# A change to a kernel

A Trainium2 kernel in Tile for eight cores. Each change is traced through the code before it is run; then its result is given, and at the end why.

## The inputs

From the reference program:

~~~python
D_MODEL = 1024
BATCH = 1
SEQ = 512
DEPTH = 2
D_MIX = D_MODEL
CA = D_MIX // 2
A_GROUPS = 8
CONV_WIDTH = 31
CB = D_MIX // 2
GB = 4
DB = CB // GB
CHUNK = 128
N_HEADS = 16
HEAD_DIM = D_MIX // N_HEADS
Q_BLOCK = 128
D_FF = 2816
N_EVEN = (DEPTH + 1) // 2
N_ODD = DEPTH // 2
EPS = 1e-6
kernel_name = "hybrid_conv_gmlp_stickbreaking_macaron"
_drawn_inputs = setup_float32
def setup_float32(seed: int = 0) -> dict:
    key = jax.random.key(0)
    ks = iter(jax.random.split(key, 32))
    f32 = jnp.float32
    def nrm(shape, fan_in):
        return jax.random.normal(next(ks), shape, f32) * (fan_in ** -0.5)
    def gain(shape):
        return 1.0 + 0.02 * jax.random.normal(next(ks), shape, f32)
    def bias(shape, s=0.02):
        return s * jax.random.normal(next(ks), shape, f32)
    return {
        "x": jax.random.normal(next(ks), (BATCH, SEQ, D_MODEL), f32),
        "g_ffn1": gain((DEPTH, D_MODEL)),
        "w_ffn1_gate": nrm((DEPTH, D_MODEL, D_FF), D_MODEL),
        "w_ffn1_up": nrm((DEPTH, D_MODEL, D_FF), D_MODEL),
        "w_ffn1_down": nrm((DEPTH, D_FF, D_MODEL), D_FF),
        "g_mix": gain((DEPTH, D_MODEL)),
        "w_in_ab": nrm((N_EVEN, D_MODEL, 2 * CA + 2 * CB), D_MODEL),
        "conv_w": nrm((N_EVEN, CONV_WIDTH, CA), CONV_WIDTH),
        "conv_b": bias((N_EVEN, CA)),
        "ln_a_g": gain((N_EVEN, CA)),
        "ln_a_b": bias((N_EVEN, CA)),
        "ln_v_g": gain((N_EVEN, GB, DB)),
        "ln_v_b": bias((N_EVEN, GB, DB)),
        "sp_w": nrm((N_EVEN, GB, CHUNK, CHUNK), CHUNK),
        "sp_b": 1.0 + bias((N_EVEN, GB, CHUNK), 0.1),
        "w_out_ab": nrm((N_EVEN, CA + CB, D_MODEL), CA + CB),
        "w_qkv": nrm((N_ODD, D_MODEL, 3 * D_MIX), D_MODEL),
        "w_o": nrm((N_ODD, D_MIX, D_MODEL), D_MIX),
        "g_ffn2": gain((DEPTH, D_MODEL)),
        "w_ffn2_gate": nrm((DEPTH, D_MODEL, D_FF), D_MODEL),
        "w_ffn2_up": nrm((DEPTH, D_MODEL, D_FF), D_MODEL),
        "w_ffn2_down": nrm((DEPTH, D_FF, D_MODEL), D_FF),
        "g_final": gain((D_MODEL,)),
    }
def setup_float32(seed=0):
    import zlib
    import numpy as np
    out = dict(_drawn_inputs(seed))
    spreads = {}
    factors = {'g_ffn1': 4.817,
     'g_mix': 2.753,
     'conv_b': 3.974,
     'ln_a_g': 7.214,
     'ln_a_b': 7.502,
     'ln_v_g': 7.275,
     'ln_v_b': 7.749,
     'g_ffn2': 6.987,
     'g_final': 2.824}
    for name, (base, spread) in spreads.items():
        noise = np.random.default_rng([zlib.crc32(name.encode()), seed]).standard_normal(out[name].shape)
        drawn = base * np.exp(spread * noise) if base else spread * noise
        out[name] = __import__('jax').numpy.asarray(drawn.astype(out[name].dtype))
    for name, factor in factors.items():
        out[name] = (out[name] * factor).astype(out[name].dtype)
    return out
def setup_inputs():
    return {k: jnp.asarray(v).astype(jnp.bfloat16) for k, v in setup_float32(0).items()}
~~~

## The kernel

This version passes the check below.

~~~python
from concourse import mybir
import concourse.bass as bass
from concourse.masks import make_identity
G = [list(range(8))]
BF = mybir.dt.bfloat16
F32 = mybir.dt.float32
ACT = mybir.ActivationFunctionType
ALU = mybir.AluOpType
AX = mybir.AxisListType
EPS = 1e-6
ALL8 = ("core_a", "core_b", "hbm")
def input_shard_spec():
    spec = {}
    for n in ("ffn1", "ffn2"):
        spec[f"w_{n}_gate"] = (None, None, ALL8)
        spec[f"w_{n}_up"] = (None, None, ALL8)
        spec[f"w_{n}_down"] = (None, ALL8, None)
    spec["conv_w"] = (None, None, ALL8)
    spec["conv_b"] = (None, ALL8)
    spec["ln_a_g"] = (None, ALL8)
    spec["ln_a_b"] = (None, ALL8)
    spec["ln_v_g"] = (None, ("core_a", "core_b"), "hbm")
    spec["ln_v_b"] = (None, ("core_a", "core_b"), "hbm")
    spec["sp_w"] = (None, ("core_a", "core_b"), None, None)
    spec["sp_b"] = (None, ("core_a", "core_b"), None)
    spec["w_o"] = (None, ALL8, None)
    return spec
def kernel(tc, ins, outs):
    nc = tc.nc
    out = outs[0]
    from contextlib import ExitStack
    ctx = ExitStack()
    with ctx:
        const = ctx.enter_context(tc.sbuf_pool(name="const", bufs=1))
        wp = ctx.enter_context(tc.sbuf_pool(name="wp", bufs=1))
        hp = ctx.enter_context(tc.sbuf_pool(name="hp", bufs=2))
        work = ctx.enter_context(tc.sbuf_pool(name="work", bufs=2))
        psm = ctx.enter_context(tc.psum_pool(name="psm", bufs=6))
        pst = ctx.enter_context(tc.psum_pool(name="pst", bufs=2))
        pid = nc.sync.partition_id()
        E_ = mybir.EngineType
        ctx.enter_context(tc.manual_schedule(engines={E_.PE, E_.Activation, E_.DVE, E_.Pool, E_.SP}))
        W = {}
        flat = {}
        queue = []
        def later(o, i):
            queue.append((o, i))
        def ffn_weights(n, l):
            t = wp.tile([128, 8704], BF, name=f"w_{n}_{l}")
            flat[n, l] = t
            g = t[:, 0:2816].rearrange("p (k f) -> p k f", k=8)
            u = t[:, 2816:5632].rearrange("p (k f) -> p k f", k=8)
            d = t[:, 5632:8704].rearrange("p (k f) -> p k f", k=3)
            W[n, l] = (g, u, d)
            gs = ins[f"w_{n}_gate"][l].rearrange("(k p) f -> p k f", p=128)
            us = ins[f"w_{n}_up"][l].rearrange("(k p) f -> p k f", p=128)
            ds_ = ins[f"w_{n}_down"][l]
            for q in range(2):
                later(g[:, 4 * q:4 * q + 4], gs[:, 4 * q:4 * q + 4])
                later(u[:, 4 * q:4 * q + 4], us[:, 4 * q:4 * q + 4])
            for q in range(3):
                w = min(128, 352 - 128 * q)
                later(d[0:w, q], ds_[128 * q:128 * q + w])
        def issue(n=1, after=None):
            for _ in range(min(n, len(queue))):
                o, i = queue.pop(0)
                dma = nc.sync.dma_start(out=o, in_=i)
                if after is not None:
                    tc.add_manual_dep(dma.ins, after.ins.name, mybir.DependencyInfo(mybir.DependencyClass.Sync, mybir.DependencyReason.DATA), reason="pace loads")
        warm = const.tile([128, 1], F32, name="warm")
        nc.vector.memset(warm[:], 0.0)
        nc.scalar.activation(warm[:], warm[:], ACT.Silu)
        vrowa = const.tile([16, 128], BF, name="vrowa")
        nc.scalar.dma_start(out=vrowa[:], in_=ins["g_ffn1"][:, :].rearrange("l (k p) -> (l k) p", p=128))
        xt = [const.tile([128, 1024], BF, name=f"xt{i}") for i in range(4)]
        def load_x(i):
            nc.sync.dma_start(out=xt[i][:], in_=ins["x"][0, i * 128:(i + 1) * 128, :])
        load_x(0)
        load_x(1)
        ffn_weights("ffn1", 0)
        issue(4)
        load_x(2)
        load_x(3)
        issue(3)
        xrow = const.tile([64, 1024], BF, name="xrow")
        for c in range(2):
            nc.sync.dma_start(out=xrow[32 * c:32 * c + 32], in_=ins["x"][0, bass.ds(pid * 32 + 256 * c, 32), :])
        vrow = const.tile([64, 128], BF, name="vrow")
        nc.vector.memset(vrow[:], 0.0)
        nc.sync.dma_start(out=vrow[0:16], in_=ins["g_mix"][:, :].rearrange("l (k p) -> (l k) p", p=128))
        nc.sync.dma_start(out=vrow[16:32], in_=ins["g_ffn2"][:, :].rearrange("l (k p) -> (l k) p", p=128))
        nc.sync.dma_start(out=vrow[32:40], in_=ins["g_final"][:].rearrange("(k p) -> k p", p=128))
        nc.sync.dma_start(out=vrow[41:42, 0:64], in_=ins["ln_a_g"][:, :])
        nc.sync.dma_start(out=vrow[42:43, 0:64], in_=ins["ln_a_b"][:, :])
        nc.sync.dma_start(out=vrow[48:63, :], in_=ins["conv_w"][0, 0:30, :].rearrange("(k j) c -> k (j c)", j=2))
        nc.sync.dma_start(out=vrow[63:64, 0:64], in_=ins["conv_w"][0, 30:31, :])
        cbrow = const.tile([1, 64], BF, name="cbrow")
        nc.sync.dma_start(out=cbrow[:], in_=ins["conv_b"][:, :])
        spw = const.tile([128, 128], BF, name="spw")
        nc.sync.dma_start(out=spw[:], in_=ins["sp_w"][0, 0])
        spb = const.tile([1, 128], BF, name="spb")
        nc.sync.dma_start(out=spb[:], in_=ins["sp_b"][0])
        lvg = const.tile([128, 64], BF, name="lvg")
        lvb = const.tile([128, 64], BF, name="lvb")
        nc.sync.dma_start(out=lvg[:], in_=ins["ln_v_g"][0].to_broadcast([128, 64]))
        nc.sync.dma_start(out=lvb[:], in_=ins["ln_v_b"][0].to_broadcast([128, 64]))
        win = wp.tile([128, 8, 320], BF, name="win")
        wi = ins["w_in_ab"][0].rearrange("(k p) f -> p k f", p=128)
        sib = nc.s_assert_within(pid + 1 - (pid % 2) * 2, 0, 7)
        for j, off in enumerate((pid * 64, pid * 64 + 512, pid * 64 + 1024, pid * 64 + 1536, sib * 64 + 1536)):
            later(win[:, :, 64 * j:64 * j + 64], wi[:, :, bass.ds(off, 64)])
        wout = wp.tile([128, 1024], BF, name="wout")
        for j in range(2):
            later(wout[64 * j:64 * j + 64], ins["w_out_ab"][0, bass.ds(pid * 64 + 512 * j, 64), :])
        ffn_weights("ffn2", 0)
        ffn_weights("ffn1", 1)
        wqkv = wp.tile([128, 8, 384], BF, name="wqkv")
        wq = ins["w_qkv"][0].rearrange("(k p) f -> p k f", p=128)
        for j in range(3):
            later(wqkv[:, :, 128 * j:128 * j + 128], wq[:, :, bass.ds(pid * 128 + 1024 * j, 128)])
        wo = wp.tile([128, 1024], BF, name="wo")
        later(wo[:], ins["w_o"][0])
        ffn_weights("ffn2", 1)
        ones = const.tile([128, 128], BF, name="ones")
        nc.vector.memset(ones[:], 1.0)
        ident = const.tile([128, 128], BF, name="ident")
        make_identity(nc, ident[:])
        mhalf = const.tile([128, 2], F32, name="mhalf")
        nc.vector.memset(mhalf[:], -0.5)
        onesd = const.tile([128, 128], BF, name="onesd")
        nc.vector.memset(onesd[:], 1.0 / 1024.0)
        nones = const.tile([128, 128], BF, name="nones")
        nc.vector.memset(nones[:], -1.0)
        negm = const.tile([128, 128], BF, name="negm")
        nc.vector.memset(negm[:], 0.0)
        ntri = const.tile([128, 128], BF, name="ntri")
        identf = const.tile([32, 32], F32, name="identf")
        nc.vector.tensor_copy(out=identf[:], in_=ident[0:32, 0:32])
        apad = const.tile([128, 544], BF, name="apad")
        wps_ = psm.tile([128, 128], F32, name="mm", tag="mm")
        for i in range(22):
            nc.tensor.matmul(wps_[:], ones[:], ones[:], start=True, stop=True)
        veca = const.tile([128, 16], F32, name="veca")
        vps = pst.tile([128, 16], BF, name="st", tag="st")
        nc.tensor.transpose(vps[:], vrowa[:], ident[0:16, 0:16])
        nc.vector.tensor_copy(out=veca[:], in_=vps[:])
        for i in range(12):
            nc.tensor.matmul(wps_[:], ones[:], ones[:], start=True, stop=True)
        vec = const.tile([128, 64], F32, name="vec")
        gcol = {("ffn1", 0): veca[:, 0:8], ("ffn1", 1): veca[:, 8:16], ("mix", 0): vec[:, 0:8], ("mix", 1): vec[:, 8:16],
                ("ffn2", 0): vec[:, 16:24], ("ffn2", 1): vec[:, 24:32], "final": vec[:, 32:40]}
        lag, lab = vec[0:64, 41:42], vec[0:64, 42:43]
        dconv = const.tile([128, 16, 64], BF, name="dconv")
        wsT = const.tile([128, 128], BF, name="wsT")
        hT = [None, None]
        def first_norm(c):
            h = [hp.tile([128, 8, 4, 32], BF, name=f"h{c}{q}", tag=f"h{c}{q}") for q in range(2)]
            hT[c] = (h, None)
            dgs = []
            for j in range(2):
                x = xt[2 * c + j]
                rs = work.tile([128, 1], F32, name="rs0")
                if c == 0:
                    sq = work.tile([128, 1024], BF, name="sqx", bufs=1)
                    ss = work.tile([128, 1], F32, name="ss0")
                    nc.scalar.activation(sq[:], x[:], ACT.Square, accum_out=ss[:])
                    nc.vector.tensor_scalar(out=rs[:], in0=ss[:], scalar1=1.0 / 1024.0, scalar2=EPS, op0=ALU.mult, op1=ALU.add)
                else:
                    bst = work.tile([128, 2, 6], F32, name="bst0")
                    for i in range(2):
                        nc.vector.bn_stats(out=bst[:, i, :], in_=x[:, 512 * i:512 * i + 512])
                    mv = work.tile([128, 2], F32, name="bmv0")
                    nc.vector.bn_aggr(out=mv[:], in_=bst[:])
                    m2 = work.tile([128, 1], F32, name="m20")
                    nc.vector.scalar_tensor_tensor(out=m2[:], in0=mv[:, 0:1], scalar=mv[:, 0:1], in1=mv[:, 1:2], op0=ALU.mult, op1=ALU.add)
                    nc.vector.tensor_scalar_add(out=rs[:], in0=m2[:], scalar1=EPS)
                nc.gpsimd.tensor_tensor(out=rs[:], in0=rs[:], in1=mhalf[:, 0:1], op=ALU.pow)
                dgs.append(rs)
            yield
            g = gcol["ffn1", 0]
            for j in range(2):
                x = xt[2 * c + j]
                dg = work.tile([128, 128], BF, name="dg")
                nc.vector.tensor_scalar_mul(out=dg[:], in0=ident[:], scalar1=dgs[j][:])
                for q in range(2):
                    tp = psm.tile([128, 4, 128], F32, name="mm", tag="mm")
                    for k in range(4):
                        kk = 4 * q + k
                        nc.tensor.matmul(tp[:, k, :], x[:, kk * 128:(kk + 1) * 128], dg[:], start=(k == 0), stop=(k == 3), skip_group_check=True)
                    if q == 0:
                        nc.vector.tensor_tensor(out=h[q][:, 4 * j:4 * j + 4], in0=tp[:].rearrange("p k (r t) -> p r k t", t=32),
                                                in1=g[:, 0:4].unsqueeze(1).unsqueeze(3).to_broadcast([128, 4, 4, 32]), op=ALU.mult)
                    else:
                        for k in range(4):
                            nc.scalar.activation(h[q][:, 4 * j:4 * j + 4, k, :], tp[:, k, :].rearrange("p (r t) -> p r t", t=32), ACT.Copy, scale=g[:, 4 + k:5 + k])
                if j == 0:
                    yield
            yield
        xo = [const.tile([128, 8, 32], F32, name=f"xo{c}") for c in range(2)]
        def own_x():
            xps = psm.tile([128, 8, 64], BF, name="mm", tag="mm")
            for k in range(8):
                nc.tensor.transpose(xps[:, k, :], xrow[:, k * 128:(k + 1) * 128], ident[0:64, 0:64])
            for c in range(2):
                nc.vector.tensor_copy(out=xo[c][:], in_=xps[:, :, 32 * c:32 * c + 32])
        def more_constants():
            nc.gpsimd.memset(apad[:], 0.0)
            vps = pst.tile([128, 64], BF, name="st", tag="st")
            nc.tensor.transpose(vps[:], vrow[:], ident[0:64, 0:64])
            nc.vector.tensor_copy(out=vec[:], in_=vps[:])
            id2 = const.tile([128, 64], F32, name="id2")
            nc.vector.tensor_add(out=id2[:], in0=ident[:, 0:64], in1=ident[:, 64:128])
            nc.vector.tensor_scalar_mul(out=id2[:], in0=id2[:], scalar1=0.5)
            nc.gpsimd.tensor_tensor(out=dconv[:], in0=id2[:].unsqueeze(1).to_broadcast([128, 16, 64]),
                                    in1=vec[:, 48:64].unsqueeze(2).to_broadcast([128, 16, 64]), op=ALU.mult)
            wps = pst.tile([128, 128], BF, name="st", tag="st")
            nc.tensor.transpose(wps[:], spw[:], ident[:])
            nc.vector.tensor_copy(out=wsT[:], in_=wps[:])
            nc.gpsimd.affine_select(out=wsT[:], in_=wsT[:], compare_op=ALU.is_ge, fill=0.0, base=0,
                                    pattern=[[1, 128]], channel_multiplier=-1)
            nc.gpsimd.affine_select(out=ntri[:], in_=nones[:], compare_op=ALU.is_ge, fill=0.0, base=0,
                                    pattern=[[-1, 128]], channel_multiplier=1)
            nc.gpsimd.affine_select(out=negm[:], in_=negm[:], compare_op=ALU.is_gt, fill=-30000.0, base=0,
                                    pattern=[[1, 128]], channel_multiplier=-1)
        ownr = [None, None]
        def preload(func):
            nc.scalar.activation(warm[:], warm[:], func)
        def rhs_of(h, k):
            return h[k // 4][:, :, k % 4, :]
        def norm_steps(c, stage_recv, scale, gkey, own_r, on_pe):
            x = xo[c]
            g = gcol[gkey]
            final = gkey == "final"
            sqs = []
            state = {}
            if final:
                rows = pst.tile([32, 1024], BF, name="st", tag="st")
            else:
                h = [hp.tile([128, 8, 4, 32], BF, name=f"h{c}{q}", tag=f"h{c}{q}") for q in range(2)]
                r = hp.tile([128, 8, 32], F32, name=f"r{c}", tag=f"r{c}")
            def piece(q):
                xq = x[:, 4 * q:4 * q + 4, :]
                if on_pe:
                    ps = psm.tile([128, 128], F32, name="mm", tag="mm")
                    for R in range(8):
                        nc.tensor.matmul(ps[:], ident[:], stage_recv[q][:, R, :], start=(R == 0), stop=(R == 7))
                    red = ps[:].rearrange("p (m t) -> p m t", t=32)
                else:
                    rt = work.tile([128, 4, 32], F32, name=f"red{c}")
                    nc.vector.tensor_reduce(out=rt[:].rearrange("p m t -> p (m t)"), in_=stage_recv[q][:].rearrange("p r f -> p f r"), axis=AX.X, op=ALU.add)
                    red = rt[:]
                if own_r is None:
                    nc.vector.scalar_tensor_tensor(out=xq, in0=red, scalar=scale, in1=xq, op0=ALU.mult, op1=ALU.add)
                else:
                    rr = work.tile([128, 4, 32], F32, name=f"rr{c}")
                    nc.vector.scalar_tensor_tensor(out=rr[:], in0=red, scalar=scale, in1=own_r.unsqueeze(1).to_broadcast([128, 4, 32]), op0=ALU.mult, op1=ALU.mult)
                    nc.vector.tensor_tensor(out=xq, in0=rr[:], in1=xq, op=ALU.add)
                xg = work.tile([128, 4, 32], BF, name=f"xg{c}")
                nc.vector.tensor_tensor(out=xg[:], in0=xq, in1=g[:, 4 * q:4 * q + 4].unsqueeze(2).to_broadcast([128, 4, 32]), op=ALU.mult)
                sq = work.tile([128, 4, 32], BF, name=f"sq{c}")
                nc.scalar.activation(sq[:], xq, ACT.Square)
                sqs.append(sq)
                if final:
                    for k in range(4):
                        nc.tensor.transpose(rows[:, (4 * q + k) * 128:(4 * q + k + 1) * 128], xg[:, k, :], ident[:])
                    return
                with tc.collective(replica_groups=G, shared_outs=[h[q][:]], sems=1, stream=f"ag{c}{q}") as cc:
                    inc = cc.remote_dma_broadcast_einops(h[q][:].rearrange("p r m t -> p r (m t)"), xg[:].rearrange("p m t -> p (m t)"),
                                                         remote_sem=cc.sems[0], repeat="R P F -> S P R F")
                    cc.wait_inc(cc.sems[0], inc, acquire=[h[q][:]])
            def stats():
                sps = pst.tile([32, 1], F32, name="st", tag="st")
                for k in range(8):
                    nc.tensor.matmul(sps[:], sqs[k // 4][:, k % 4, :], onesd[:, 0:1], start=(k == 0), stop=(k == 7))
                ms = work.tile([32, 1], F32, name=f"ms{c}")
                nc.vector.tensor_scalar_add(out=ms[:], in0=sps[:], scalar1=EPS)
                nc.gpsimd.tensor_tensor(out=ms[:], in0=ms[:], in1=mhalf[0:32, 0:1], op=ALU.pow)
                state["ms"] = ms
            def gather_rms():
                rps = pst.tile([128, 32], F32, name="st", tag="st")
                nc.tensor.matmul(rps[:], state["ms"][:].to_broadcast([32, 128]), identf[:], start=True, stop=True)
                rs = hp.tile([128, 32], F32, name=f"rsend{c}", tag=f"rsend{c}")
                nc.scalar.copy(out=rs[:], in_=rps[:])
                with tc.collective(replica_groups=G, shared_outs=[r[:]], sems=1, stream=f"rms{c}") as cc:
                    inc = cc.remote_dma_broadcast_einops(r[:], rs[:], remote_sem=cc.sems[0], repeat="R P F -> S P R F")
                    cc.wait_inc(cc.sems[0], inc, acquire=[r[:]])
                hT[c] = (h, r[:].rearrange("p r t -> p (r t)"))
                ownr[c] = rs[:]
            def gather_rows():
                y = work.tile([32, 1024], BF, name=f"y{c}")
                nc.scalar.activation(y[:, 0:512], rows[:, 0:512], ACT.Copy, scale=state["ms"][:])
                nc.vector.tensor_scalar_mul(out=y[:, 512:1024], in0=rows[:, 512:1024], scalar1=state["ms"][:])
                every = flat[("ffn1", "ffn2")[c], 0][0:32, 0:8192].rearrange("p (r f) -> p r f", r=8)
                with tc.collective(replica_groups=G, shared_outs=[every], sems=1, stream=f"fin{c}") as cc:
                    inc = cc.remote_dma_broadcast_einops(every, y[:], remote_sem=cc.sems[0], repeat="R P F -> S P R F")
                    cc.wait_inc(cc.sems[0], inc, acquire=[every])
                nc.sync.dma_start(out=out[0, 256 * c:256 * c + 256, :].rearrange("(r p) f -> p r f", p=32), in_=every)
            return [lambda: piece(0), lambda: piece(1), stats, gather_rows if final else gather_rms]
        def project_out(c, lhs, rhs, nk, recvs, dve=False):
            for q in range(2):
                stage = hp.tile([128, 8, 4, 32], BF, name=f"stage{c}{q}", tag=f"stage{c}{q}", bufs=1)
                for m2 in range(2):
                    ps = psm.tile([128, 2, 256], F32, name="mm", tag="mm")
                    for k in range(nk):
                        for mm in range(2):
                            m = 4 * q + 2 * m2 + mm
                            last = nc.tensor.matmul(ps[:, mm, :], lhs(k, m), rhs(k), start=(k == 0 and mm == 0), stop=(k == nk - 1), skip_group_check=True)
                    o = stage[:, :, 2 * m2:2 * m2 + 2, :].rearrange("p s m t -> p m s t")
                    i = ps[:].rearrange("p m (s t) -> p m s t", t=32)
                    if dve and m2 == 1:
                        nc.vector.tensor_copy(out=o, in_=i)
                    else:
                        nc.scalar.copy(out=o, in_=i)
                    if m2 == 0:
                        yield last
                recv = hp.tile([128, 8, 128], BF, name=f"recv{c}{q}", tag=f"recv{c}{q}", bufs=1)
                with tc.collective(replica_groups=G, shared_outs=[recv[:]], sems=1, stream=f"rs{c}{q}") as cc:
                    inc = cc.remote_dma_broadcast_einops(recv[:], stage[:].rearrange("p s m t -> p s (m t)"), remote_sem=cc.sems[0], rearrange="R P S F -> S P R F")
                    cc.wait_inc(cc.sems[0], inc, acquire=[recv[:]])
                recvs.append(recv)
                yield last
        def ffn(c, key, recvs):
            wg, wu, wd = W[key]
            acts = [None] * 3
            pss = {}
            sgs = {}
            def width(m):
                return 128 if m < 2 else 96
            for kind, m in (("g", 0), ("g", 1), ("u", 0), ("g", 2), ("u", 1), ("u", 2)):
                h, r = hT[c]
                mw = width(m)
                w = wg if kind == "g" else wu
                ps = psm.tile([128, 256], F32, name="mm", tag="mm")
                for k in range(8):
                    last = nc.tensor.matmul(ps[0:mw], w[:, k, m * 128:m * 128 + mw], rhs_of(h, k), start=(k == 0), stop=(k == 7))
                if kind == "g":
                    sg = work.tile([128, 256], F32, name=f"sg{c}{m}", bufs=1)
                    if r is None:
                        nc.scalar.activation(sg[0:mw], ps[0:mw], ACT.Silu)
                    else:
                        gn = work.tile([128, 256], F32, name="gn")
                        nc.vector.tensor_tensor(out=gn[0:mw], in0=ps[0:mw], in1=r[0:mw], op=ALU.mult)
                        nc.scalar.activation(sg[0:mw], gn[0:mw], ACT.Silu)
                    sgs[m] = sg
                else:
                    a = work.tile([128, 256], BF, name=f"act{c}{m}", bufs=1)
                    nc.vector.tensor_tensor(out=a[0:mw], in0=sgs[m][0:mw], in1=ps[0:mw], op=ALU.mult)
                    acts[m] = a
                yield last
            yield from project_out(c, lambda k, m: wd[0:width(k), k, m * 128:(m + 1) * 128], lambda k: acts[k][0:width(k)], 3, recvs)
        def token_major(ps, r, c):
            sb = work.tile([128, 256], BF, name=f"tmaj{c}")
            nc.vector.tensor_tensor(out=sb[:], in0=ps[:], in1=r, op=ALU.mult)
            tp = pst.tile([128, 2, 128], BF, name="st", tag="st")
            for j in range(2):
                nc.tensor.transpose(tp[:, j, :], sb[:, j * 128:(j + 1) * 128], ident[:])
            return tp
        def project_in(w, h):
            ps = psm.tile([128, 256], F32, name="mm", tag="mm")
            mw = w.shape[2]
            for k in range(8):
                last = nc.tensor.matmul(ps[0:mw], w[:, k, :], rhs_of(h, k), start=(k == 0), stop=(k == 7))
            return ps, last
        def conv_mixer(c, recvs):
            h, r = hT[c]
            c0 = 30 + 256 * c
            vg, last = project_in(win[:, :, 0:128], h)
            gn = work.tile([64, 256], F32, name="gnc")
            nc.vector.scalar_tensor_tensor(out=gn[:], in0=vg[64:128, :], scalar=0.5, in1=r[64:128], op0=ALU.mult, op1=ALU.mult)
            th = work.tile([64, 256], F32, name="th")
            nc.scalar.activation(th[:], gn[:], ACT.Tanh)
            val = work.tile([64, 256], F32, name="val")
            nc.vector.tensor_tensor(out=val[:], in0=vg[0:64, :], in1=r[0:64], op=ALU.mult)
            yield last
            vps, last = project_in(win[:, :, 192:320], h)
            nc.vector.scalar_tensor_tensor(out=apad[0:64, c0:c0 + 256], in0=th[:], scalar=1.0, in1=val[:], op0=ALU.add, op1=ALU.mult)
            nc.vector.scalar_tensor_tensor(out=apad[64:128, c0 - 1:c0 + 255], in0=th[:], scalar=1.0, in1=val[:], op0=ALU.add, op1=ALU.mult)
            sb = work.tile([128, 256], BF, name="tmaj")
            nc.vector.tensor_tensor(out=sb[:], in0=vps[:], in1=r, op=ALU.mult)
            yield last
            ups = psm.tile([128, 256], F32, name="mm", tag="mm")
            for k in range(8):
                last = nc.tensor.matmul(ups[64:128, :], win[:, k, 128:192], rhs_of(h, k), start=(k == 0), stop=(k == 7))
            us = work.tile([128, 256], F32, name="us")
            nc.vector.tensor_tensor(out=us[64:128], in0=ups[64:128], in1=r[64:128], op=ALU.mult)
            yield last
            y = psm.tile([128, 2, 64], F32, name="mm", tag="mm")
            for j in range(2):
                for kk in range(16):
                    t0 = 2 * kk + 256 * c + 128 * j
                    nc.tensor.matmul(y[:, j, :], apad[:, t0:t0 + 128], dconv[:, kk, :], start=(j == 0 and kk == 0), stop=False, skip_group_check=True)
                last = nc.tensor.matmul(y[:, j, :], ones[0:1, :], cbrow[:], start=False, stop=True, skip_group_check=True)
            sts = work.tile([128, 2, 6], F32, name="sts")
            for j in range(2):
                nc.vector.bn_stats(out=sts[:, j, :], in_=y[:, j, :])
            stg = hp.tile([128, 8, 2, 6], F32, name=f"stg{c}", tag=f"stg{c}")
            with tc.collective(replica_groups=G, shared_outs=[stg[:]], sems=1, stream=f"st{c}") as cc:
                inc = cc.remote_dma_broadcast_einops(stg[:].rearrange("p r j s -> p r (j s)"), sts[:].rearrange("p j s -> p (j s)"), remote_sem=cc.sems[0], repeat="R P F -> S P R F")
                cc.wait_inc(cc.sems[0], inc, acquire=[stg[:]])
            yield last
            tp = pst.tile([128, 2, 128], BF, name="st", tag="st")
            for j in range(2):
                nc.tensor.transpose(tp[:, j, :], sb[:, j * 128:(j + 1) * 128], ident[:])
            st = work.tile([128, 2, 6], F32, name="bst")
            mv = work.tile([128, 2, 2], F32, name="bmv")
            for j in range(2):
                nc.vector.bn_stats(out=st[:, j], in_=tp[:, j, :])
            for j in range(2):
                nc.vector.bn_aggr(out=mv[:, j], in_=st[:, j])
            vr = work.tile([128, 2], F32, name="vr")
            nc.vector.tensor_scalar_add(out=vr[:], in0=mv[:, :, 1], scalar1=EPS)
            nc.gpsimd.tensor_tensor(out=vr[:], in0=vr[:], in1=mhalf[:], op=ALU.pow)
            vb = work.tile([128, 2, 64], BF, name="vbf")
            for j in range(2):
                vn = work.tile([128, 64], F32, name=f"vn{j}")
                nc.vector.scalar_tensor_tensor(out=vn[:], in0=tp[:, j, 0:64], scalar=mv[:, j, 0:1], in1=lvg[:], op0=ALU.subtract, op1=ALU.mult)
                nc.vector.scalar_tensor_tensor(out=vb[:, j], in0=vn[:], scalar=vr[:, j:j + 1], in1=lvb[:], op0=ALU.mult, op1=ALU.add)
            yield last
            spp = psm.tile([128, 256], F32, name="mm", tag="mm")
            for j in range(2):
                nc.tensor.matmul(spp[64:128, j * 128:(j + 1) * 128], vb[:, j], wsT[:], start=(j == 0), stop=False, skip_group_check=True)
                last = nc.tensor.matmul(spp[64:128, j * 128:(j + 1) * 128], ones[0:1, 0:64], spb[:], start=False, stop=True, skip_group_check=True)
            ab = work.tile([128, 256], BF, name=f"ab{c}", bufs=1)
            nc.vector.tensor_tensor(out=ab[64:128], in0=us[64:128], in1=spp[64:128], op=ALU.mult)
            yield last
            mva = work.tile([128, 2, 2], F32, name="mva")
            for j in range(2):
                nc.vector.bn_aggr(out=mva[:, j], in_=stg[:, :, j, :])
            rn = work.tile([128, 2], F32, name="rn")
            nc.vector.tensor_scalar_add(out=rn[:], in0=mva[:, :, 1], scalar1=EPS)
            nc.gpsimd.tensor_tensor(out=rn[:], in0=rn[:], in1=mhalf[:], op=ALU.pow)
            an = work.tile([128, 2, 64], BF, name="an")
            for j in range(2):
                nc.vector.tensor_scalar(out=an[:, j], in0=y[:, j, :], scalar1=mva[:, j, 0:1], scalar2=rn[:, j:j + 1], op0=ALU.subtract, op1=ALU.mult)
            at = pst.tile([64, 2, 128], BF, name="st", tag="st")
            for j in range(2):
                last = nc.tensor.transpose(at[:, j, :], an[:, j], ident[:])
            nc.scalar.activation(ab[0:64], at[:].rearrange("p j t -> p (j t)"), ACT.Silu, bias=lab, scale=lag)
            yield last
            yield from project_out(c, lambda k, m: wout[:, m * 128:(m + 1) * 128], lambda k: ab[:], 1, recvs, dve=True)
        kT = const.tile([128, 512], BF, name="kT")
        vS = const.tile([128, 4, 128], BF, name="vS")
        def attention(c, recvs):
            h, r = hT[c]
            ps, last = project_in(wqkv[:, :, 128:256], h)
            nc.vector.tensor_tensor(out=kT[:, 256 * c:256 * c + 256], in0=ps[:], in1=r, op=ALU.mult)
            yield last
            qT = work.tile([128, 256], BF, name="qT")
            ps, last = project_in(wqkv[:, :, 0:128], h)
            nc.vector.scalar_tensor_tensor(out=qT[:], in0=ps[:], scalar=0.125, in1=r, op0=ALU.mult, op1=ALU.mult)
            yield last
            ps, last = project_in(wqkv[:, :, 256:384], h)
            sb = work.tile([128, 256], BF, name="tmaj")
            nc.vector.tensor_tensor(out=sb[:], in0=ps[:], in1=r, op=ALU.mult)
            yield last
            nb = 2 * c + 2
            lo = [128 if i == nb - 1 else 0 for i in range(nb)]
            sp = {}
            aa = {}
            def logits(hd, i2):
                p0 = 64 * hd
                t = psm.tile([128, 2, 256], F32, name="mm", tag="mm")
                for i in (2 * i2, 2 * i2 + 1):
                    zz = t[:, i % 2, :]
                    nc.tensor.matmul(zz[:, lo[i]:256], kT[p0:p0 + 64, i * 128:(i + 1) * 128], qT[p0:p0 + 64, lo[i]:256],
                                     start=(i % 2 == 0), stop=False, skip_group_check=True)
                    if i >= nb - 2:
                        d0 = 0 if i == nb - 2 else 128
                        nc.tensor.matmul(zz[:, d0:d0 + 128], ident[:], negm[:], start=False, stop=False, skip_group_check=True)
                return t
            for hd in range(2):
                for i2 in reversed(range(nb // 2)):
                    t = logits(hd, i2)
                    s = work.tile([128, 2, 256], BF, name=f"sp{hd}{i2}", bufs=1)
                    for i in (2 * i2 + 1, 2 * i2):
                        if i == nb - 1 or i == nb - 2:
                            nc.scalar.activation(s[:, i % 2, lo[i]:256], t[:, i % 2, lo[i]:256], ACT.Softplus)
                        sp[i, hd] = s[:, i % 2, :]
                    if i2 != nb // 2 - 1:
                        nc.scalar.activation(s[:], t[:], ACT.Softplus)
                if hd == 0:
                    tp = pst.tile([128, 2, 128], BF, name="st", tag="st")
                    for j in range(2):
                        nc.tensor.transpose(tp[:, j, :], sb[:, j * 128:(j + 1) * 128], ident[:])
                    nc.vector.tensor_copy(out=vS[:, 2 * c:2 * c + 2, :], in_=tp[:])
                else:
                    preload(ACT.Exp)
                yield last
            for hd in range(2):
                for i2 in reversed(range(nb // 2)):
                    t = logits(hd, i2)
                    a = work.tile([128, 2, 256], BF, name=f"at{hd}{i2}", bufs=1)
                    for i in (2 * i2 + 1, 2 * i2):
                        for j in range(i, nb):
                            last = nc.tensor.matmul(t[:, i % 2, lo[j]:256], (ntri if j == i else nones)[:], sp[j, hd][:, lo[j]:256],
                                                    start=False, stop=(j == nb - 1), skip_group_check=True)
                        if i == nb - 1 or i == nb - 2:
                            nc.scalar.activation(a[:, i % 2, lo[i]:256], t[:, i % 2, lo[i]:256], ACT.Exp)
                        aa[i, hd] = a[:, i % 2, :]
                    if i2 != nb // 2 - 1:
                        nc.scalar.activation(a[:], t[:], ACT.Exp)
                if hd == 1:
                    preload(ACT.Softplus if c == 0 else ACT.Silu)
                yield last
            ops_ = psm.tile([128, 256], F32, name="mm", tag="mm")
            for hd in range(2):
                p0 = 64 * hd
                for i in range(nb):
                    last = nc.tensor.matmul(ops_[p0:p0 + 64, lo[i]:256], vS[:, i, p0:p0 + 64], aa[i, hd][:, lo[i]:256], start=(i == 0), stop=(i == nb - 1), skip_group_check=True)
            oT = work.tile([128, 256], BF, name="oT")
            nc.vector.tensor_copy(out=oT[:], in_=ops_[:])
            yield last
            yield from project_out(c, lambda k, m: wo[:, m * 128:(m + 1) * 128], lambda k: oT[:], 1, recvs, dve=True)
        stages = [
            (lambda c, rv: ffn(c, ("ffn1", 0), rv), 0.5, ("mix", 0)),
            (conv_mixer, 1.0, ("ffn2", 0)),
            (lambda c, rv: ffn(c, ("ffn2", 0), rv), 0.5, ("ffn1", 1)),
            (lambda c, rv: ffn(c, ("ffn1", 1), rv), 0.5, ("mix", 1)),
            (attention, 1.0, ("ffn2", 1)),
            (lambda c, rv: ffn(c, ("ffn2", 1), rv), 0.5, "final"),
        ]
        steps = [None, None]
        norms = [[], []]
        lastmm = [None]
        def half(c):
            for st, (fn, scale, gkey) in enumerate(stages):
                recvs = []
                own = None
                it = fn(c, recvs)
                for last in it:
                    if own is None and st in (0, 2, 3, 5):
                        own = ownr[c]
                    if len(recvs) == 2:
                        norms[c].extend(norm_steps(c, recvs, scale, gkey, own, (st, c) in ((0, 1), (1, 0), (3, 1), (4, 0), (5, 1))))
                    lastmm[0] = last
                    yield
        steps = [half(0), half(1)]
        def run(script):
            for ch in script:
                if ch in "AB":
                    next(steps["AB".index(ch)])
                elif ch in "ab":
                    norms["ab".index(ch)].pop(0)()
                elif ch == "L":
                    issue(1, lastmm[0])
        prep = first_norm(0)
        for _ in prep:
            pass
        prep = first_norm(1)
        run("A")
        next(prep)
        run("AAAL")
        next(prep)
        run("AAL")
        next(prep)
        run("AL")
        own_x()
        run("AL")
        more_constants()
        run("ALA")
        run("aBLBaBLBLBaLBaBLBBLB")
        ffn_a = "bALAbALAAbAALbALAA"
        ffn_b = ffn_a.replace("A", "B").replace("b", "a")
        run("AbAbALbALbBBABALBAALAAABBaBBaBBBaa")
        run(ffn_a)
        run(ffn_b)
        run(ffn_a)
        run(ffn_b)
        preload(ACT.Softplus)
        run("AbAbAbAAbBBAABAAAAABBaaBBaaBBBBB")
        run(ffn_a)
        run(ffn_b)
        run("bbbb")
~~~

## The check

Each version is built for the chip and then run in the instruction-level simulator with its race detector on. The run must end, and the outputs must be finite and agree with the reference within bounds. A version can fail by a data race, a semaphore race, a deadlock, NaN or inf, wrong values, a read of memory that it has not written, or a refusal by the build. The simulator fills memory that was never written with NaN and refuses most reads of bytes that still belong to an earlier tile. Tile gives a tile its slot at its first write; tiles of one tag take their slots in the order in which the code first writes them, while other ready work may be reordered; a deadlock over slots is found when the kernel is built. The race detector takes semaphore waits and drains, with what follows from them, as order. Queue order serves between TensorE's matmuls and transposes, except in the row-tile case below; on another engine it does not order a compute instruction's write after an earlier compute instruction's read, whatever the distance. It also counts as data races, when nothing orders them, two engines on one PSUM bank and 32-partition quadrant, reads included; two matmuls from different row tiles of one tiling mode into one bank and quadrant; and two Pool instructions in which different Q7 cores both read or both write the same 16 partitions, the cores being counted from each operand's start partition. A wait on an engine's compute instruction covers its earlier compute instructions. Most reads of SBUF or PSUM bytes last written under another tensor's name are refused, padding included.

## Change 1, to the kernel above

~~~diff
--- before.py
+++ after.py
@@ -117,7 +117,8 @@
         wqkv = wp.tile([128, 8, 384], BF, name="wqkv")
         wq = ins["w_qkv"][0].rearrange("(k p) f -> p k f", p=128)
         for j in range(3):
-            later(wqkv[:, :, 128 * j:128 * j + 128], wq[:, :, bass.ds(pid * 128 + 1024 * j, 128)])
+            for q in range(2):
+                later(wqkv[:, 4 * q:4 * q + 4, 128 * j:128 * j + 128], wq[:, 4 * q:4 * q + 4, bass.ds(pid * 128 + 1024 * j, 128)])
         wo = wp.tile([128, 1024], BF, name="wo")
         later(wo[:], ins["w_o"][0])
         ffn_weights("ffn2", 1)
@@ -234,7 +235,7 @@
             sqs = []
             state = {}
             if final:
-                rows = pst.tile([32, 1024], BF, name="st", tag="st")
+                xgs = []
             else:
                 h = [hp.tile([128, 8, 4, 32], BF, name=f"h{c}{q}", tag=f"h{c}{q}") for q in range(2)]
                 r = hp.tile([128, 8, 32], F32, name=f"r{c}", tag=f"r{c}")
@@ -258,11 +259,13 @@
                 xg = work.tile([128, 4, 32], BF, name=f"xg{c}")
                 nc.vector.tensor_tensor(out=xg[:], in0=xq, in1=g[:, 4 * q:4 * q + 4].unsqueeze(2).to_broadcast([128, 4, 32]), op=ALU.mult)
                 sq = work.tile([128, 4, 32], BF, name=f"sq{c}")
-                nc.scalar.activation(sq[:], xq, ACT.Square)
+                if on_pe:
+                    nc.vector.tensor_tensor(out=sq[:], in0=xq, in1=xq, op=ALU.mult)
+                else:
+                    nc.scalar.activation(sq[:], xq, ACT.Square)
                 sqs.append(sq)
                 if final:
-                    for k in range(4):
-                        nc.tensor.transpose(rows[:, (4 * q + k) * 128:(4 * q + k + 1) * 128], xg[:, k, :], ident[:])
+                    xgs.append(xg)
                     return
                 with tc.collective(replica_groups=G, shared_outs=[h[q][:]], sems=1, stream=f"ag{c}{q}") as cc:
                     inc = cc.remote_dma_broadcast_einops(h[q][:].rearrange("p r m t -> p r (m t)"), xg[:].rearrange("p m t -> p (m t)"),
@@ -276,11 +279,20 @@
                 nc.vector.tensor_scalar_add(out=ms[:], in0=sps[:], scalar1=EPS)
                 nc.gpsimd.tensor_tensor(out=ms[:], in0=ms[:], in1=mhalf[0:32, 0:1], op=ALU.pow)
                 state["ms"] = ms
+                if final:
+                    for q in range(2):
+                        rows = psm.tile([32, 512], BF, name="mm", tag="mm")
+                        for k in range(4):
+                            nc.tensor.transpose(rows[:, k * 128:(k + 1) * 128], xgs[q][:, k, :], ident[:])
+                        state[q] = rows
             def gather_rms():
                 rps = pst.tile([128, 32], F32, name="st", tag="st")
                 nc.tensor.matmul(rps[:], state["ms"][:].to_broadcast([32, 128]), identf[:], start=True, stop=True)
                 rs = hp.tile([128, 32], F32, name=f"rsend{c}", tag=f"rsend{c}")
-                nc.scalar.copy(out=rs[:], in_=rps[:])
+                if on_pe:
+                    nc.vector.tensor_copy(out=rs[:], in_=rps[:])
+                else:
+                    nc.scalar.copy(out=rs[:], in_=rps[:])
                 with tc.collective(replica_groups=G, shared_outs=[r[:]], sems=1, stream=f"rms{c}") as cc:
                     inc = cc.remote_dma_broadcast_einops(r[:], rs[:], remote_sem=cc.sems[0], repeat="R P F -> S P R F")
                     cc.wait_inc(cc.sems[0], inc, acquire=[r[:]])
@@ -288,8 +300,8 @@
                 ownr[c] = rs[:]
             def gather_rows():
                 y = work.tile([32, 1024], BF, name=f"y{c}")
-                nc.scalar.activation(y[:, 0:512], rows[:, 0:512], ACT.Copy, scale=state["ms"][:])
-                nc.vector.tensor_scalar_mul(out=y[:, 512:1024], in0=rows[:, 512:1024], scalar1=state["ms"][:])
+                nc.scalar.activation(y[:, 0:512], state[0][:], ACT.Copy, scale=state["ms"][:])
+                nc.vector.tensor_scalar_mul(out=y[:, 512:1024], in0=state[1][:], scalar1=state["ms"][:])
                 every = flat[("ffn1", "ffn2")[c], 0][0:32, 0:8192].rearrange("p (r f) -> p r f", r=8)
                 with tc.collective(replica_groups=G, shared_outs=[every], sems=1, stream=f"fin{c}") as cc:
                     inc = cc.remote_dma_broadcast_einops(every, y[:], remote_sem=cc.sems[0], repeat="R P F -> S P R F")
@@ -307,7 +319,7 @@
                             last = nc.tensor.matmul(ps[:, mm, :], lhs(k, m), rhs(k), start=(k == 0 and mm == 0), stop=(k == nk - 1), skip_group_check=True)
                     o = stage[:, :, 2 * m2:2 * m2 + 2, :].rearrange("p s m t -> p m s t")
                     i = ps[:].rearrange("p m (s t) -> p m s t", t=32)
-                    if dve and m2 == 1:
+                    if dve == 2 or dve and m2 == 1:
                         nc.vector.tensor_copy(out=o, in_=i)
                     else:
                         nc.scalar.copy(out=o, in_=i)
@@ -384,12 +396,32 @@
             us = work.tile([128, 256], F32, name="us")
             nc.vector.tensor_tensor(out=us[64:128], in0=ups[64:128], in1=r[64:128], op=ALU.mult)
             yield last
+            tp = pst.tile([128, 2, 128], BF, name="st", tag="st")
+            for j in range(2):
+                nc.tensor.transpose(tp[:, j, :], sb[:, j * 128:(j + 1) * 128], ident[:])
+            st = work.tile([128, 2, 6], F32, name="bst")
+            mv = work.tile([128, 2, 2], F32, name="bmv")
+            for j in range(2):
+                nc.vector.bn_stats(out=st[:, j], in_=tp[:, j, :])
+            for j in range(2):
+                nc.vector.bn_aggr(out=mv[:, j], in_=st[:, j])
+            vr = work.tile([128, 2], F32, name="vr")
+            nc.vector.tensor_scalar_add(out=vr[:], in0=mv[:, :, 1], scalar1=EPS)
+            nc.gpsimd.tensor_tensor(out=vr[:], in0=vr[:], in1=mhalf[:], op=ALU.pow)
+            vb = work.tile([128, 2, 64], BF, name="vbf")
+            for j in range(2):
+                vn = work.tile([128, 64], F32, name=f"vn{j}")
+                nc.vector.scalar_tensor_tensor(out=vn[:], in0=tp[:, j, 0:64], scalar=mv[:, j, 0:1], in1=lvg[:], op0=ALU.subtract, op1=ALU.mult)
+                nc.vector.scalar_tensor_tensor(out=vb[:, j], in0=vn[:], scalar=vr[:, j:j + 1], in1=lvb[:], op0=ALU.mult, op1=ALU.add)
+            yield last
             y = psm.tile([128, 2, 64], F32, name="mm", tag="mm")
             for j in range(2):
                 for kk in range(16):
                     t0 = 2 * kk + 256 * c + 128 * j
                     nc.tensor.matmul(y[:, j, :], apad[:, t0:t0 + 128], dconv[:, kk, :], start=(j == 0 and kk == 0), stop=False, skip_group_check=True)
                 last = nc.tensor.matmul(y[:, j, :], ones[0:1, :], cbrow[:], start=False, stop=True, skip_group_check=True)
+                if j == 0:
+                    yield last
             sts = work.tile([128, 2, 6], F32, name="sts")
             for j in range(2):
                 nc.vector.bn_stats(out=sts[:, j, :], in_=y[:, j, :])
@@ -397,24 +429,6 @@
             with tc.collective(replica_groups=G, shared_outs=[stg[:]], sems=1, stream=f"st{c}") as cc:
                 inc = cc.remote_dma_broadcast_einops(stg[:].rearrange("p r j s -> p r (j s)"), sts[:].rearrange("p j s -> p (j s)"), remote_sem=cc.sems[0], repeat="R P F -> S P R F")
                 cc.wait_inc(cc.sems[0], inc, acquire=[stg[:]])
-            yield last
-            tp = pst.tile([128, 2, 128], BF, name="st", tag="st")
-            for j in range(2):
-                nc.tensor.transpose(tp[:, j, :], sb[:, j * 128:(j + 1) * 128], ident[:])
-            st = work.tile([128, 2, 6], F32, name="bst")
-            mv = work.tile([128, 2, 2], F32, name="bmv")
-            for j in range(2):
-                nc.vector.bn_stats(out=st[:, j], in_=tp[:, j, :])
-            for j in range(2):
-                nc.vector.bn_aggr(out=mv[:, j], in_=st[:, j])
-            vr = work.tile([128, 2], F32, name="vr")
-            nc.vector.tensor_scalar_add(out=vr[:], in0=mv[:, :, 1], scalar1=EPS)
-            nc.gpsimd.tensor_tensor(out=vr[:], in0=vr[:], in1=mhalf[:], op=ALU.pow)
-            vb = work.tile([128, 2, 64], BF, name="vbf")
-            for j in range(2):
-                vn = work.tile([128, 64], F32, name=f"vn{j}")
-                nc.vector.scalar_tensor_tensor(out=vn[:], in0=tp[:, j, 0:64], scalar=mv[:, j, 0:1], in1=lvg[:], op0=ALU.subtract, op1=ALU.mult)
-                nc.vector.scalar_tensor_tensor(out=vb[:, j], in0=vn[:], scalar=vr[:, j:j + 1], in1=lvb[:], op0=ALU.mult, op1=ALU.add)
             yield last
             spp = psm.tile([128, 256], F32, name="mm", tag="mm")
             for j in range(2):
@@ -484,7 +498,8 @@
                         nc.tensor.transpose(tp[:, j, :], sb[:, j * 128:(j + 1) * 128], ident[:])
                     nc.vector.tensor_copy(out=vS[:, 2 * c:2 * c + 2, :], in_=tp[:])
                 else:
-                    preload(ACT.Exp)
+                    if c == 1:
+                        preload(ACT.Exp)
                 yield last
             for hd in range(2):
                 for i2 in reversed(range(nb // 2)):
@@ -499,8 +514,8 @@
                         aa[i, hd] = a[:, i % 2, :]
                     if i2 != nb // 2 - 1:
                         nc.scalar.activation(a[:], t[:], ACT.Exp)
-                if hd == 1:
-                    preload(ACT.Softplus if c == 0 else ACT.Silu)
+                if hd == 1 and c == 1:
+                    preload(ACT.Silu)
                 yield last
             ops_ = psm.tile([128, 256], F32, name="mm", tag="mm")
             for hd in range(2):
@@ -510,7 +525,7 @@
             oT = work.tile([128, 256], BF, name="oT")
             nc.vector.tensor_copy(out=oT[:], in_=ops_[:])
             yield last
-            yield from project_out(c, lambda k, m: wo[:, m * 128:(m + 1) * 128], lambda k: oT[:], 1, recvs, dve=True)
+            yield from project_out(c, lambda k, m: wo[:, m * 128:(m + 1) * 128], lambda k: oT[:], 1, recvs, dve=2 - c)
         stages = [
             (lambda c, rv: ffn(c, ("ffn1", 0), rv), 0.5, ("mix", 0)),
             (conv_mixer, 1.0, ("ffn2", 0)),
@@ -547,27 +562,27 @@
         for _ in prep:
             pass
         prep = first_norm(1)
+        run("AL")
+        next(prep)
+        run("LALALALALA")
+        next(prep)
+        next(prep)
+        run("ALA")
+        own_x()
         run("A")
-        next(prep)
-        run("AAAL")
-        next(prep)
-        run("AAL")
-        next(prep)
-        run("AL")
-        own_x()
-        run("AL")
         more_constants()
-        run("ALA")
-        run("aBLBaBLBLBaLBaBLBBLB")
-        ffn_a = "bALAbALAAbAALbALAA"
+        run("A")
+        run("aBLBaBLBBaLBBaBBB")
+        ffn_a = "bALAbALAALbAAbAAA"
         ffn_b = ffn_a.replace("A", "B").replace("b", "a")
-        run("AbAbALbALbBBABALBAALAAABBaBBaBBBaa")
+        run("AbALbAbAAbALBBLBAALAAAABBBaaaBaBBBBB")
         run(ffn_a)
         run(ffn_b)
         run(ffn_a)
         run(ffn_b)
         preload(ACT.Softplus)
-        run("AbAbAbAAbBBAABAAAAABBaaBBaaBBBBB")
+        run("AbAbAbAbALBBBBBLAAAAAAALBBaaBaaLBBBB")
         run(ffn_a)
+        run("L" * len(queue))
         run(ffn_b)
         run("bbbb")
~~~

### Trace

**1. Hunks in order.**
- `wqkv` loads: three queue entries become six, each covering four k-blocks.
- `norm_steps`: the final `rows` tile leaves tag `st`. `xgs` is kept, and two `rows` [32,512] tiles under tag `mm` are made in `stats`.
- With `on_pe`, the squares and the `rs` copy move from ScalarE to VectorE.
- `gather_rows` reads `state[0]` and `state[1]`.
- `project_out`: `dve == 2` sends both copies to VectorE.
- `conv_mixer`: the `tp`/`vb` block moves ahead of `y`, and a yield is added between the two `j` of `y`.
- `attention`: preloads run for c=1 only; `dve=2 - c`.
- Scripts: the order of A, B, a, b and L is new, and `run("L" * len(queue))` is added.

**2. Step counts.** Does each half still land on stage boundaries? ffn yields 6+4=10. The mixer now yields 8+4=12. Attention yields 8+4=12.
- Stage 0, A: `"AL"` 1, `"LALALALALA"` 5, `"ALA"` 2, `"A"`, `"A"`, total 10.
- Stage 0, B in `"aBLBaBLBBaLBBaBBB"`: 10, with four `a`.
- Mixer string: 12 A, 12 B, four of each lower letter.
- `ffn_a`: 10 A and four `b`.
- Attention string: A 5+7=12, B 5+2+1+4=12, four of each lower letter.

`norms[c].extend` runs at the last yield of a stage, so every `pop(0)` finds its entry. `next(prep)` is called three times, matching the three yields of `first_norm(1)`, before the first B. These counts agree.

**3. PSUM tags.** Does the moved `y` or `rows` hold an `mm` slot too long? `y` is first written in A5 and last read in A8. Between them come B1, B2, B3 and A7, four `mm` tiles (the fourth `b` is `gather_rms`, which uses `st`). That makes five live of six. For B, two `piece` tiles and one `spp` lie between. The final `rows` pair for c=0 is followed by two B steps with one tile each before `gather_rows`, so four. All fit. The `y` bank has one `start` at `j == 0 and kk == 0`, and no other tile shares that bank across the new yield.

**4. Slots of the `sp` tags.** `name=f"sp{hd}{i2}", bufs=1` is shared by both halves, and now B4 and B5 (softplus) come before A6 and A7, which read A's tiles. Is this a cycle? ScalarE in B4 waits for `sp00` to be released by A6's matmuls on TensorE. TensorE reaches A6 after the logits of B4 and B5. In tag `mm` the order is A5 t, B1, B2, B3, B4 two tiles, B5 two tiles, A6 t, A7 t. B5's two take the slots of A5 t and B1; A6 t and A7 t take those of B2 and B3. A5 t is read by a ScalarE operation issued before B4, and B1 to B3 are read by VectorE. So TensorE goes on to A6 and A7 without needing the blocked ScalarE operation, and `sp00` and `sp10` come free. A8's `ops_` takes B4's first tile, whose softplus writes `sp01`, a tag that A never used. No cycle appears, given order kept per engine.

**5. Operand legality.** The bf16 transposes go to a bf16 PSUM tile at even contiguous runs, which the Trainium skill's PSUM page states land at their own addresses. `tensor_tensor(out=sq[:], in0=xq, in1=xq)` has both inputs in SBUF at partition 0. `nc.vector.tensor_copy(out=rs[:], in_=rps[:])` reads fp32 PSUM, which VectorE may do. `xgs` holds two tiles of tag `xg{c}` with two buffers, and no third is made, since it is the final norm. `state[q]` is written in `stats`, ahead of `gather_rows`. The moved block's `sb` is written in A2 and read in A4, with two buffers.

**6. Load queue.** Are the weights still issued before they are read? After the first seven entries (drained by `issue(4)` and `issue(3)`) the queue is numbered:
- `win` 1–5, `wout` 6–7;
- ffn2/0 8–14, ffn1/1 15–21;
- `wqkv` 22–27 (j=0: 22, 23; j=1: 24, 25; j=2: 26, 27);
- `wo` 28, ffn2/1 29–35.

Each `L` issues one. Counting:
- `"AL"` 1, `"LALALALALA"` 5 (6), `"ALA"` 1 (7);
- `"aBLBaBLBBaLBBaBBB"` 3 (10);
- the mixer string, `AbAL`, `bAbAAbAL`, `BBL`, `BAAL`: 4 (14);
- `ffn_a = "bALAbALAALbAAbAAA"` 3, run as a, b, a, b: 17, 20, 23, 26.

**7. Early readers.** The mixer's first A comes after 10, so `win` and `wout` are there. Stage 2 begins after 14, so all of ffn2/0 is issued. Stage 3 A begins after 20; entry 21, `d[0:96, 2]`, goes out at the first `L` after A1, and `project_out` reads it at A7. These close, the last by one entry.

**8. Attention.** It begins with 26 issued. A1 reads `wqkv[:, :, 128:256]` (24, 25), present. A2 reads `wqkv[:, :, 0:128]` (22, 23), present. A3 runs `project_in(wqkv[:, :, 256:384], h)`, whose loop `for k in range(8)` reads `w[:, k, :]` for k=4..7. Those bytes are entry 27, `wqkv[:, 4:8, 256:384]`. The string is `"AbAbAbAbALBBBBB..."`: its first `L` follows A5. So the DMA is written into the program after the matmuls that read its destination.

Could a dependency pull it ahead? The read is traced before the write, so the only relation is write after read, and the SP engine is in `manual_schedule`. `issue(1, lastmm[0])` moreover makes that DMA wait for A3's last matmul, itself one of the matmuls that read its destination. Nothing else writes this region of `wqkv`; the tile has its own name in `wp` with one buffer. The four matmuls read bytes never written.

**9. Later places.** Attention adds four, reaching 30: ffn2/1 has only g and u of q=0. In the last `ffn_a`, A1 reads gate k=4..7, entry 31, which is issued only by the `L` after A1. Entries 34 and 35 (`d` of q=1 and q=2) go out in `run("L" * len(queue))`, after A7 to A10 have read `wd`. The same fault recurs there. `wo` (28) is issued after B5, before A9, and is safe.

**10. Weighing.** The slot orders, PSUM use and operands hold on the printed lines. The load schedule does not: with six `wqkv` entries and fewer `L`, A3 of attention reads half of the V weights before any write, on every schedule. The simulator holds NaN there, so a NaN report is the neighbouring symptom, but the first event is the read of never-written memory. The forecast is a failure by such a read.

Verdict before the run: it reads memory that it has not written, or goes out of bounds (chance of passing: 3 in 100).

### Result

The version deadlocked.

~~~text
concourse.bass_interp.DeadlockException: Deadlock detected!
Tile sp00_1920 (needed by I-1921, InstActivation from kernel.py::494) is waiting for a slot of tag 'sp00' (without tag= or offset=, a tile's tag is its name) of pool 'work' (bufs=1); all of that tag's slots are held by sp00_1853.
If the tiles on a line above must be live at the same time, raise bufs= for their tag or give some of them another tag.
Core 0, ins I-1932, InstActivation from kernel.py::491 deadlocked waiting for instruction I-1921, InstActivation from kernel.py::494 to start in instruction I-1932
Core 0, ins I-1933, InstActivation from kernel.py::491 deadlocked waiting for instruction I-1932, InstActivation from kernel.py::491 to start in instruction I-1933
Core 0, ins I-1938, InstActivation from kernel.py::494 deadlocked waiting for instruction I-1933, InstActivation from kernel.py::491 to start in instruction I-1938
Core 0, ins I-1939, InstActivation from kernel.py::228 deadlocked waiting for instruction I-1938, InstActivation from kernel.py::494 to start in instruction I-1939
Core 0, ins I-1948, InstActivation from kernel.py::513 deadlocked waiting for instruction I-1939, InstActivation from kernel.py::228 to start in instruction I-1948
Core 0, ins I-1949, InstMatmult from kernel.py::510 deadlocked waiting for instruction I-1948, InstActivation from kernel.py::513 to complete in instruction I-1949
Core 0, ins I-1950, InstMatmult from kernel.py::510 deadlocked waiting for instruction I-1948, InstActivation from kernel.py::513 to complete in instruction I-1950
Core 0, ins I-1950, InstMatmult from kernel.py::510 deadlocked waiting for instruction I-1949, InstMatmult from kernel.py::510 to start in instruction I-1950
Core 0, ins I-1951, InstActivation from kernel.py::513 deadlocked waiting for instruction I-1949, InstMatmult from kernel.py::510 to complete in instruction I-1951
Core 0, ins I-1951, InstActivation from kernel.py::513 deadlocked waiting for in
~~~

## Trying a fix

`sp00_1920` belongs to I-1921, line 494: B4's full softplus for `hd=0`, `i2=0`. It wants the one buffer held by A's `sp00_1853`. ScalarE queues B5's softplus and preload behind it, then A6's Exp I-1948. A6's next matmuls, I-1949 and I-1950, wait for that Exp because they write the bank it reads, yet they must read `sp00_1853` before its release. The new attention script, which puts B4 before A6, closes this cycle; the message is cut after it. Separate tags per half are needed; restoring A6 ahead of B4 would lose the grouping of Softplus calls. Steps 8 and 9 also hold: entry 27 follows attention's A3, and entries 31, 34 and 35 follow their readers, so loads must come earlier.

~~~diff
--- before.py
+++ after.py
@@ -486,5 +486,5 @@
                 for i2 in reversed(range(nb // 2)):
                     t = logits(hd, i2)
-                    s = work.tile([128, 2, 256], BF, name=f"sp{hd}{i2}", bufs=1)
+                    s = work.tile([128, 2, 256], BF, name=f"sp{c}{hd}{i2}", bufs=1)
                     for i in (2 * i2 + 1, 2 * i2):
                         if i == nb - 1 or i == nb - 2:
@@ -582,7 +582,7 @@
         run(ffn_b)
         preload(ACT.Softplus)
-        run("AbAbAbAbALBBBBBLAAAAAAALBBaaBaaLBBBB")
+        run("ALbAbLAbAbALBBLBBLBLAAAAAAALBBaaBaaLBBBB")
+        run("L" * len(queue))
         run(ffn_a)
-        run("L" * len(queue))
         run(ffn_b)
         run("bbbb")
~~~

B's softplus no longer needs A's buffers, so ScalarE reaches A6's Exp. The `at` tags are safe, since A8 precedes B6. Two more tiles cost 2 KiB per partition, on a counted total of about 193 KiB against 208. The script keeps 12 A, 12 B and four of each lower letter; entry 27 now follows A1, 34 are issued by its end, and the flush issues 35 before the last `ffn_a`. The risk is another order fault behind the deadlock. Chance of passing: 79 in 100.

The patched version passed the check.

The pass confirms that the cycle is gone. It does not show that the load edits were needed, and the patched version was not run on a chip. "Separate tags per half are needed" is too strict: `bufs=2` on the `sp` tags would also give half B its own buffers, at 4 KiB per partition instead of 2. The cause's "entries 31, 34 and 35" leaves one out: 32 followed A3, which reads it; the patched attention script mends that too. The change keeps its Softplus grouping; the patch gives up 2 KiB per partition and pacing loads through the last `ffn_a`.

## Why change 1 failed

The rule is the message's own: a tag's buffers must cover all its tiles that are live together. With `bufs=1`, a second tile can be written only where nothing that the first tile's last readers wait for is queued behind that write. The old script kept this: `AbAbAbAAbBBAABAAAAABB` ran A6 and A7 before B4, so half A's `sp` tiles were free by then.

The load queue has a second rule, recounted but shown by no run: an entry must be issued in the program before the step that reads its bytes, because a dependency on an earlier read only makes the load later. Before the change each third of `wqkv` was one entry and the scripts issued all three in time.

On a chip. The build stops while the instructions are being ordered, so no program exists and nothing reaches a chip.

The trace in hindsight. Step 4 went wrong. It asked the right question about `sp{hd}{i2}`, then closed it with "TensorE goes on to A6 and A7 without needing the blocked ScalarE operation". Only the PSUM slots were checked, not the waits inside A6, where the loop puts an `Exp` between matmuls into the same one-bank `t`. The Trainium skill's PSUM page asks for guarding by bank, not by address, so the later matmuls wait for that `Exp`.

Step 10 repeated the error by saying that the slot orders hold, and ranked a run-time read first, though a slot deadlock stops the build.

The recount supports steps 6 and 8. Step 9 names entries 31, 34 and 35 but leaves out 32, which went out after A3 of the last `ffn_a` had read it. No run reached these reads. In the patched version entry 27 goes out after attention's A1, and all 35 are issued before the last `ffn_a`.

To carry over. When a script reorders two halves that share a `bufs=1` tag on an engine in program order, follow what releases the first half's tile through every wait, including same-bank waits inside a step, and check that none sits behind the second half's write.
